# A change to a kernel

A Trainium2 kernel in Tile. Each change is traced through the code before it is run; then its result is given, and at the end why.

## The inputs

From the reference program:

~~~python
D_MODEL = 1024
BATCH = 1
SEQ = 256
DEPTH = 1
DEC_BATCH = 1
DEC_SEQ = 32
PAST_LEN = 256
CHUNK = 64
A_HEADS = 4
A_HEAD_DIM = 256
A_WIDTH = A_HEADS * A_HEAD_DIM
B_HEADS = 8
B_HEAD_DIM = 128
B_WIDTH = B_HEADS * B_HEAD_DIM
IDX_HEADS = 8
IDX_DIM = 64
TOPK_MAX = 256
Q_BLOCK = 16
N_BUCKETS = 32
MAX_DISTANCE = 128
LN_EPS = 1e-5
HEAD_NORM_EPS = 1e-6
DN_ALPHA = (2 * DEPTH) ** 0.25
DN_BETA = (8 * DEPTH) ** -0.25
COL_SIZES = (A_WIDTH, A_WIDTH, A_WIDTH, A_WIDTH, A_WIDTH, A_HEADS, A_HEADS,
             B_WIDTH, B_WIDTH, B_WIDTH, B_WIDTH, IDX_HEADS * IDX_DIM, IDX_DIM, IDX_HEADS,
             D_MODEL, D_MODEL)
IN_COLS = sum(COL_SIZES)
kernel_name = 'hybrid_mlstm_dsa_stream_step'
_drawn_inputs = setup_inputs
def setup_inputs(seed: int = 0) -> dict:
    key = jax.random.key(seed)
    ks = jax.random.split(key, 20)
    nrm = lambda i, shape: jax.random.normal(ks[i], shape, jnp.float32)
    return {
        'x_prompt': nrm(0, (BATCH, SEQ, D_MODEL)),
        'x_sample': nrm(1, (DEC_BATCH, DEC_SEQ, D_MODEL)),
        'cache_k': nrm(2, (DEC_BATCH, PAST_LEN, B_HEADS, B_HEAD_DIM)),
        'cache_v': nrm(3, (DEC_BATCH, PAST_LEN, B_HEADS, B_HEAD_DIM)),
        'cache_idx_k': nrm(4, (DEC_BATCH, PAST_LEN, IDX_DIM)),
        'state_C': nrm(5, (DEC_BATCH, A_HEADS, A_HEAD_DIM, A_HEAD_DIM)) * 0.1,
        'state_n': nrm(6, (DEC_BATCH, A_HEADS, A_HEAD_DIM)) * 0.5,
        'state_m': nrm(7, (DEC_BATCH, A_HEADS)),
        'w_in': nrm(8, (D_MODEL, IN_COLS)) * (D_MODEL ** -0.5),
        'b_gates': jnp.concatenate([0.1 * nrm(9, (A_HEADS,)),
                                    jnp.linspace(3.0, 6.0, A_HEADS, dtype=jnp.float32) + 0.01 * nrm(10, (A_HEADS,))]),
        'a_norm_g': 1.0 + 0.01 * nrm(11, (A_WIDTH,)),
        'w_out_a': nrm(12, (A_WIDTH, D_MODEL)) * (A_WIDTH ** -0.5) * DN_BETA,
        'w_out_b': nrm(13, (B_WIDTH, D_MODEL)) * (B_WIDTH ** -0.5) * DN_BETA,
        'w_o': nrm(14, (D_MODEL, D_MODEL)) * (D_MODEL ** -0.5) * DN_BETA,
        'rel_bias': 0.2 * nrm(15, (N_BUCKETS, B_HEADS)),
        'ln_g': 1.0 + 0.01 * nrm(16, (D_MODEL,)),
        'ln_b': 0.01 * nrm(17, (D_MODEL,)),
    }
def setup_inputs(seed=0):
    import zlib
    import numpy as np
    out = dict(_drawn_inputs(seed))
    spreads = {}
    factors = {'cache_k': 4.35,
     'cache_v': 3.473,
     'cache_idx_k': 3.929,
     'a_norm_g': 8.0,
     'w_out_b': 2.891,
     'rel_bias': 8.0,
     'ln_g': 5.714,
     'ln_b': 5.743}
    for name, (base, spread) in spreads.items():
        noise = np.random.default_rng([zlib.crc32(name.encode()), seed]).standard_normal(out[name].shape)
        drawn = base * np.exp(spread * noise) if base else spread * noise
        out[name] = __import__('jax').numpy.asarray(drawn.astype(out[name].dtype))
    for name, factor in factors.items():
        out[name] = (out[name] * factor).astype(out[name].dtype)
    return out
~~~

## The kernel

This version passes the check below. Parts that the changes do not touch are left out, as marked.

~~~python
from collections import defaultdict
from contextlib import ExitStack
import numpy as np
import concourse.bass as bass
import concourse.tile as tile
from concourse import mybir
from concourse._compat import with_exitstack
F32 = mybir.dt.float32
F32R = mybir.dt.float32r
BF = mybir.dt.bfloat16
AF = mybir.ActivationFunctionType
OP = mybir.AluOpType
AX = mybir.AxisListType
PSUM = bass.MemoryType.PSUM
DRAM = bass.MemoryType.DRAM
D = 1024
TP = 256
TS = 32
T = TP + TS
KT = D // 128
AH, AD = 4, 256
BH, BD = 8, 128
IH, ID = 8, 64
CHUNK = 64
WARM = 15
MID = 4
FIRST = 5
LATE = 5
CROW = 272
LEAD = T + 128 * FIRST
CALM = 8
PAST = 256
ALPHA = 2.0 ** 0.25
LN_EPS = 1e-5
HEAD_EPS = 1e-6
NREL = 416
REL0 = 287
RUNS = (8, 12, 16, 23, 32, 46, 64, 91)
MASK = -1e30
NOT_ADMISSIBLE = -3.0e38
TAKEN = -3.39e38
TAKEN_LIMIT = -3.2e38
SIZES = [("qa", 1024), ("ka", 1024), ("va", 1024), ("oa", 1024), ("za", 1024), ("ia", 4), ("fa", 4),
         ("qb", 1024), ("kb", 1024), ("vb", 1024), ("zb", 1024), ("qi", 512), ("ki", 64), ("wi", 8),
         ("ga", 1024), ("gb", 1024)]
START = {}
_o = 0
for _n, _s in SIZES:
    START[_n] = _o
    _o += _s
def tile_order():
    order = [("sm", 0)] + [("qi", j) for j in range(4)]
    for h in range(BH):
        order += [("qb", h), ("kb", h)]
        if h == 3:
            order += [("vb", j) for j in range(8)]
    for h in range(AH):
        for n in ("qa", "ka"):
            order += [(n, 2 * h), (n, 2 * h + 1)]
    order += [("va", j) for j in range(8)]
    order += [("zb", j) for j in range(8)]
    for h in range(AH):
        for j in (2 * h, 2 * h + 1):
            order += [("oa", j), ("za", j)]
    for j in range(8):
        order += [("gb", j), ("wb", j)]
    for j in range(8):
        order += [("ga", j), ("wa", j)]
    order += [("wo", k) for k in range(KT)]
    return order
ORDER = tile_order()
NT = len(ORDER)
POS = {t: i for i, t in enumerate(ORDER)}
def ap_of(t, offset, dims):
    return bass.AP(tensor=t.tensor, offset=t.offset + offset, ap=dims)
@with_exitstack
def body(ctx, tc, a, o):
    nc = tc.nc
    pe, act, dve, pool, sp = nc.tensor, nc.scalar, nc.vector, nc.gpsimd, nc.sync
    P = ctx.enter_context(tc.tile_pool(name="keep", bufs=1))
    ps = ctx.enter_context(tc.tile_pool(name="ps", bufs=1, space=PSUM))
    dr = ctx.enter_context(tc.tile_pool(name="dr", bufs=1, space=DRAM))
    ctx.enter_context(tc.manual_schedule())
    def sb(name, shape, dt=F32, tag=None, bufs=1):
        return P.tile(shape, dt, name=name, tag=tag or name, bufs=bufs)
    def bank(name, n=512):
        return ps.tile([128, 512], F32, name=name, tag="side", bufs=6)
    jobs = defaultdict(list)
    procs = []
    def at(slot, fn, *args):
        jobs[slot].append((fn, args))
    def start(slot, gen):
        at(slot, procs.append, gen)
    quads = tuple(slice(32 * i, 32 * i + 32) for i in range(4))
    def carry(out, turned, rows):
        for i in rows:
            for k in range(4):
                pool.tensor_copy(out(quads[k], quads[i]), turned(quads[i], quads[k]))
    store, lazy, masked = {}, {}, []
    stage = {}
    split = {}
    high = set()
    loaded = set()
    def load_tile(t):
        if t >= NT or t in loaded:
            return
        loaded.add(t)
        stage[t] = sb(f"wst{t}", [128, KT * 128], tag="wst", bufs=8)
        sp.dma_start(stage[t], a["w"][:, t - FIRST])
    def pair(name):
        if name == NT - 1:
            own = sb("wown", [128, 2, KT * 128], F32R, tag="a1")
            return own[:, 0], own[:, 1]
        return (sb(f"wh{name}", [128, KT * 128], F32R, tag="wh", bufs=4),
                sb(f"wl{name}", [128, KT * 128], F32R, tag="wl", bufs=4))
    def split_hi(t):
        if t >= NT or t in high:
            return
        load_tile(t)
        split[t] = pair(t)
        act.copy(split[t][0], stage[t])
        high.add(t)
    def split_lo(t):
        if t >= NT:
            return
        wh, wl = split[t]
        dve.tensor_tensor(wl, stage[t], wh.bitcast(F32), OP.subtract)
    xh = sb("xh", [128, KT, T], F32R)
    xl = sb("xl", [128, KT, T], F32R)
    wp = bank("warm_p")
    ones = nc.const_aps.tensor(1.0, (128, 256), BF)
    def keep_warm(n):
        for _ in range(n):
            pe.matmul(wp[:, :256], lhsT=ones[:, :128], rhs=ones, start=True, stop=True)
    keep_warm(WARM)
    early = sb("early", [128, 2064], tag="v1l")
    bms = early[:, 512:1088].rearrange("p (g t) -> p g t", g=2)
    kiT = early[:, 1088:1376]
    cki = early[:, 1376:1632]
    early2 = sb("early2", [8, NREL + 40], tag="vaT")
    rtab, rbt = early2[:, 0:NREL], early2[:, NREL:]
    lead = [sb(f"wst_k{k}", [128, KT * 128], tag="wst", bufs=8) for k in range(KT)]
    cut = T + 128
    mid = cut + 256
    sp.dma_start(lead[0][:, 0:cut], a["first"][:, 0, 0:cut])
    act.dma_start(lead[0][:, cut:mid], a["first"][:, 0, cut:mid])
    act.dma_start(lead[0][:, mid:LEAD], a["first"][:, 0, mid:])
    sp.dma_start(lead[1][:, 0:T], a["first"][:, 1, 0:T])
    sp.dma_start(lead[1][:, T:LEAD], a["first"][:, 1, T:])
    for k in range(2, KT):
        sp.dma_start(lead[k][:, 0:LEAD], a["first"][:, k])
    whf = sb("whf", [128, 256], F32R, tag="a1")
    leads = []
    for k in range(KT):
        raw = lead[k]
        act.copy(xh[:, k], raw[:, 0:T])
        dve.tensor_tensor(xl[:, k], raw[:, 0:T], xh[:, k].bitcast(F32), OP.subtract)
        if k == 0:
            leads.append(([raw[:, T:LEAD]], None))
            continue
        wh, wl = pair(f"_k{k}")
        c = 256 if k == 1 else 0
        if c:
            dve.tensor_copy(whf, raw[:, T:T + c])
        act.copy(wh[:, c:LEAD - T], raw[:, T + c:LEAD])
        for part, cols in ((whf, slice(0, c)), (wh, slice(c, LEAD - T))):
            if cols.stop:
                own = slice(T + cols.start, T + cols.stop)
                dve.tensor_tensor(wl[:, cols], raw[:, own], part[:, cols].bitcast(F32), OP.subtract)
        leads.append(([whf, wh] if c else [wh], wl))
    for t in range(FIRST, FIRST + 3):
        load_tile(t)
    cst = sb("cst", [128, TS + 12])
    sp.dma_start(cst, a["cst"])
    smask, small, bz, ang = cst[:, 0:TS], cst[0:4, TS:TS + 3], cst[:, TS + 3:TS + 4], cst[:, TS + 4:TS + 12]
    load_tile(FIRST + 3)
    sp.dma_start(rbt, a["rel_bias"])
    load_tile(FIRST + 4)
    sp.dma_start(cki, ap_of(a["cache_idx_k"], 0, [[0, 2], [PAST, 64], [1, PAST]]))
    def bias_table():
        r = rtab
        row = dr.tile([8, 384], F32, name="rrow")
        rows = dr.tile([8, 320], F32, name="rrows")
        scr = dr.tile([128, 8, 384], F32, name="rscr")
        scs = dr.tile([TS, 8, 320], F32, name="rscs")
        pool.tensor_copy(r[:, REL0 - 7:REL0 + 1], rbt[:, 32:40])
        pool.tensor_copy(r[:, REL0 + 1:REL0 + 8], rbt[:, 17:24])
        for i, n in enumerate(RUNS):
            end = RUNS[i + 1] if i < 7 else 288
            pool.tensor_copy(r[:, REL0 - end + 1:REL0 - n + 1], rbt[:, 8 + i:9 + i].to_broadcast([8, end - n]))
            end = min(end, 129)
            pool.tensor_copy(r[:, REL0 + n:REL0 + end], rbt[:, 24 + i:25 + i].to_broadcast([8, end - n]))
            if i == 3:
                yield
        yield
        sp.dma_start(row, r[:, REL0 - 255:REL0 + 129])
        sp.dma_start(rows, r[:, 0:320])
        yield
        yield
        for c in range(0, 128, 64):
            sp.dma_start(scr[c:c + 64], ap_of(row, 0, [[0, 64], [1, 8 * 384]]))
            yield
        sp.dma_start(scs, ap_of(rows, 0, [[0, TS], [1, 8 * 320]]))
        yield
        yield
        yield
        bm = sb("bm", [128, 8, 384], tag="a5")
        store["bm"] = bm
        sp.dma_start(bm[:, :, 0:256], ap_of(scr, 127, [[8 * 384 - 1, 128], [384, 8], [1, 256]]))
        yield
        for i in range(4):
            sp.dma_start(bms[32 * i:32 * i + 32],
                         ap_of(scs, i * 320 + 31, [[8 * 320 - 1, TS], [4 * 320, 2], [1, T]]))
        yield
        yield
        pool.tensor_copy(bm[:, :, 256:384], bm[:, :, 128:256])
    start(8, bias_table())
    wn = sb("wn", [128, 8])
    wp0 = sb("wp0", [128, 4])
    ws = sb("ws", [128, 2])
    gnat = sb("gnat", [128, 2, 3, 4])
    gns = sb("gns", [128, 3])
    wms = sb("wms", [128, TS])
    decb = sb("decb", [128, 4])
    qscale = sb("qscale", [128, 4, TS])
    wsb = sb("wsb", [128, 4, TS])
    wmat = sb("wmat", [128, 4, 384])
    def evac_small(p):
        sm = early[:, 1632:1920]
        store["sm"] = sm
        act.copy(sm, p[:, :T])
        at(cur[0] + 1, small_parts)
    def small_parts():
        sm = store["sm"]
        act.copy(kiT[0:64], sm[0:64])
        dve.tensor_copy(kiT[64:128], sm[0:64])
        act.copy(kih, kiT[:, :TP])
        dve.tensor_tensor(kil, kiT[:, :TP], kih.bitcast(F32), OP.subtract)
        at(cur[0] + 3, sample_keys)
        gt = sb("gt", [4, 7, T], tag="stC")
        ig = gt[:, 0]
        store["gt"] = gt
        store["ig"] = ig
        act.activation(ig, sm[64:68], AF.Identity, bias=small[:, 0:1])
        start(cur[0] + 1, gates())
        procs.append(index_weights())
        at(cur[0] + 3, lambda: sp.dma_start(o["idx_k"], kiT[0:64]))
    def sample_keys():
        for c, keys in ((slice(0, PAST), cki), (slice(PAST, T), kiT[:, TP:T])):
            act.copy(ksh[:, c], keys)
            dve.tensor_tensor(ksl[:, c], keys, ksh[:, c].bitcast(F32), OP.subtract)
    def index_weights():
        store["rows"] = dr.tile([36, T], F32, name="rwi")
        sp.dma_start(store["rows"], store["sm"][64:100])
        rows = store["rows"][4:12]
        yield
        sp.dma_start(wn, ap_of(rows, 128, [[1, 128], [T, 8], [1, 1]]))
        for e in range(2):
            sp.dma_start(wp0[64 * e:64 * e + 64], ap_of(rows, e * T + 64, [[1, 64], [2 * T, 4], [1, 1]]))
        yield
        for i in range(4):
            sp.dma_start(ws[32 * i:32 * i + 32], ap_of(rows, 2 * i * T + TP, [[1, TS], [T, 2], [1, 1]]))
        c8 = float(np.float32(IH ** -0.5))
        for w in (wn, wp0):
            dve.tensor_scalar(w, w, c8, ID ** -0.5, op0=OP.mult, op1=OP.mult)
        yield
        dve.tensor_scalar(ws, ws, c8, ID ** -0.5, op0=OP.mult, op1=OP.mult)
    def gates():
        ig = store["ig"]
        t = [store["gt"][:, 2 + i] for i in range(4)]
        ones = store["gt"][:, 6]
        pool.memset(store["gt"][:, 5:7], 1.0)
        g9 = sb("g9", [128, 5, 9])
        z, e, f, q, r = (g9[:, i] for i in range(5))
        yield
        sp.dma_start(z, ap_of(store["rows"], 32 * T, [[9, 128], [1, 9]]))
        yield
        yield
        dve.tensor_scalar(z, z, bz, None, op0=OP.add)
        dve.scalar_tensor_tensor(f, z, -1.0, z, op0=OP.mult, op1=OP.max)
        yield
        act.activation(e, f, AF.Exp, scale=-1.0)
        yield
        dve.tensor_scalar(f, e, 2.0, None, op0=OP.add)
        dve.reciprocal(f, f)
        dve.tensor_mul(f, f, e)
        dve.tensor_mul(q, f, f)
        dve.tensor_scalar(r, q, 1.0 / 17.0, None, op0=OP.mult)
        yield
        for k in range(7, 0, -1):
            dve.scalar_tensor_tensor(r, r, 1.0 / (2 * k + 1), q, op0=OP.add, op1=OP.mult)
        yield
        dve.scalar_tensor_tensor(r, r, 1.0, f, op0=OP.add, op1=OP.mult)
        dve.tensor_scalar(z, z, 0.0, None, op0=OP.min)
        dve.scalar_tensor_tensor(z, r, -2.0, z, op0=OP.mult, op1=OP.add)
        lrow = dr.tile([128, 9], F32, name="rlf")
        sp.dma_start(lrow, z)
        yield
        yield
        lf = t[1]
        sp.dma_start(lf, ap_of(lrow, 0, [[T, 4], [1, T]]))
        yield
        yield
        b, m = t[0], t[2]
        dve.tensor_tensor_scan(b[:, :TP], ones[:, :TP], lf[:, :TP], 0.0, op0=OP.mult, op1=OP.add)
        dve.tensor_tensor_scan(b[:, TP:], ones[:, TP:], lf[:, TP:], 0.0, op0=OP.mult, op1=OP.add)
        yield
        dve.tensor_tensor_scan(m[:, :TP], lf[:, :TP], ig[:, :TP], 0.0, op0=OP.add, op1=OP.max)
        dve.tensor_tensor_scan(m[:, TP:], lf[:, TP:], ig[:, TP:], small[:, 2:3], op0=OP.add, op1=OP.max)
        yield
        gt = store["gt"]
        g, emn, wst, u, tail = (gt[:, i] for i in (0, 1, 2, 3, 5))
        ums, dec = tail[:, 0:TS], tail[:, TS:TS + 1]
        dve.tensor_sub(g, ig, b)
        dve.tensor_sub(u, b, m)
        dve.tensor_scalar(ums, u[:, TP:], small[:, 2:3], None, op0=OP.add)
        m_out = sb("m_out", [4, 2])
        dve.tensor_copy(m_out[:, 0:1], m[:, TP - 1:TP])
        dve.tensor_copy(m_out[:, 1:2], m[:, T - 1:T])
        at(cur[0] + 3, lambda: sp.dma_start(o["m"], m_out))
        yield
        act.activation(emn, m, AF.Exp, scale=-1.0)
# ... lines 323 to 327 left out
        rows = dr.tile([6, 4, T], F32, name="rgate")
# ... lines 329 to 332 left out
        for bl in range(2):
            sp.dma_start(gnat[:, bl].rearrange("p q h -> p (q h)"), ap_of(rows, 128 * bl, [[1, 128], [T, 12], [1, 1]]))
        yield
        for q in range(3):
            sp.dma_start(gns[:, q:q + 1], ap_of(rows, 4 * q * T + TP, [[T, 4], [1, TS], [1, 1]]))
        sp.dma_start(wms, ap_of(rows, 12 * T + TP, [[T, 4], [0, TS], [1, TS]]))
        yield
        sp.dma_start(qscale, ap_of(rows, 20 * T, [[0, 128], [T, 4], [1, TS]]))
        sp.dma_start(wsb, ap_of(rows, 8 * T + TP, [[0, 128], [T, 4], [1, TS]]))
        sp.dma_start(decb, ap_of(rows, 20 * T + TS, [[0, 128], [T, 4], [1, 1]]))
        sp.dma_start(wmat[:, :, 0:256], ap_of(rows, 12 * T, [[0, 128], [T, 4], [1, TP]]))
        yield
        yield
# ... lines 346 to 362 left out
    def evac_qi(j, p):
        half = (slice(0, 64), slice(64, 128))
        parts = [(e, slice(t0, t1), slice(c, c + t1 - t0))
                 for e, t0, t1, c in ((0, 64, 128, 128), (0, 128, 256, 0), (1, 64, 256, 192))]
        for e, new, c in parts:
            act.copy(qst[half[e], j, c], p[half[e], new])
        for e in range(2):
            act.copy(qis[half[e], e, j], p[half[e], TP:T])
        for e, new, c in parts:
            own, other = half[e], half[1 - e]
            dve.tensor_tensor(qst[other, j, c], p[own, new], qst[own, j, c].bitcast(F32), OP.subtract)
        for e in range(2):
            own, other = half[e], half[1 - e]
            dve.tensor_tensor(qis[other, e, j], p[own, TP:T], qis[own, e, j].bitcast(F32), OP.subtract)
    def index():
# ... lines 378 to 380 left out
        for j in range(IH // 2):
            p = [bank(f"ix{j}{e}") for e in range(2)]
            both = p[1][:, 256:384]
            pe.matmul(both, lhsT=qst[:, j, 128:256].bitcast(F32), rhs=kiT[:, 0:128], start=True, stop=True)
            for e in range(2):
                for k in (kih, kil):
                    pe.matmul(p[e][:, 0:256], lhsT=qst[:, j, 256 * e:256 * e + 128], rhs=k, start=(k is kih), stop=(k is kil))
            for e in range(2):
                h = 2 * j + e
# ... lines 390 to 392 left out
                for c, w in ((slice(0, 256), wn[:, h:h + 1]), (slice(256, 384), wp0[:, j:j + 1]))[:1 + e]:
                    if j == 0 and (e == 0 or c.start):
                        dve.tensor_scalar(acc[:, c], r[:, c], w, None, op0=OP.mult)
                    else:
                        dve.scalar_tensor_tensor(acc[:, c], r[:, c], w, acc[:, c], op0=OP.mult, op1=OP.add)
            yield
            if j == 1:
                q = [bank(f"ixs{par}") for par in range(2)]
                for par in range(2):
                    for k in (ksh, ksl):
                        pe.matmul(q[par][:, :T], lhsT=qis[:, par].rearrange("p i t -> p (i t)"), rhs=k,
                                  start=(k is ksh), stop=(k is ksl))
                for par in range(2):
                    dve.tensor_scalar(srel[par], q[par][:, :T], 0.0, ws[:, par:par + 1], op0=OP.max, op1=OP.mult)
                dve.tensor_tensor(srel[0], srel[0], srel[1], OP.add)
            if j == 2:
                act.copy(accs[0:64], srel[0][64:128])
                pool.tensor_tensor(accs[0:64], accs[0:64], srel[0][0:64], OP.add)
            if j == 3:
                act.copy(srel[1][0:32], accs[32:64])
                pool.tensor_tensor(accs[0:32], accs[0:32], srel[1][0:32], OP.add)
            yield
        for i in range(1, 4):
            act.copy(accs[32 * i:32 * i + 32], accs[0:32])
        odd = sb("odd", [128, 384], tag="lg", bufs=3)
        dve.tensor_copy(odd[64:128, 0:128], acc[0:64, 256:384])
# ... lines 419 to 421 left out
        for r in range(9):
# ... lines 423 to 430 left out
            yield
        bm = store["bm"]
        dve.memset(acc[0:64, 256:256 + 64], TAKEN)
        dve.memset(acc[0:64, 256 + 64:384], NOT_ADMISSIBLE)
# ... lines 435 to 441 left out
        for h in range(0, 8, 2):
            dve.tensor_tensor(bm[:, h:h + 2], bm[:, h:h + 2], mk[:, None, :].to_broadcast([128, 2, 384]), OP.add)
            masked.extend((h, h + 1))
            yield
    qbT = sb("qbT", [128, 8, T], tag="a1")
    kbT = sb("kbT", [128, 8, T], tag="a2")
    vn = sb("vn", [128, 2, D], tag="a6")
# ... lines 449 to 451 left out
    def load_cache_k():
        lazy["ckT"] = sb("ckT", [128, 8, PAST], tag="a4")
        sp.dma_start(lazy["ckT"], a["cache_k"])
# ... lines 455 to 457 left out
    def two_parts(name, src, hi_tag, lo_tag, bufs=1):
        hi, lo = (sb(f"{name}{n}", list(src.shape), F32R, tag=t, bufs=bufs) for n, t in (("h", hi_tag), ("l", lo_tag)))
        act.copy(hi, src)
        dve.tensor_tensor(lo, src, hi.bitcast(F32), OP.subtract)
        return hi, lo
    def three(out, lh, ll, rh, rl, first=True, last=True):
        pe.matmul(out, lhsT=lh, rhs=rh, start=first, stop=False)
        pe.matmul(out, lhsT=lh, rhs=rl, start=False, stop=False)
        pe.matmul(out, lhsT=ll, rhs=rh, start=False, stop=last)
    def sample_logits():
        two = range(2)
        lazy["as"] = q = [bank(f"as{g}") for g in two]
        for c, keys in ((slice(0, 256), lazy["ckT"]), (slice(256, T), kbT[:, :, TP:T])):
            for g in two:
                for i in range(4):
                    h = 4 * g + i
                    pe.matmul(q[g][32 * i:32 * i + 32, c], lhsT=qbT[:, h, TP:T], rhs=keys[:, h], start=True, stop=True)
    def attn_sample():
        while "sample" not in masked:
# ... lines 477 to 506 left out
        for g in two:
            for b in range(3):
                for i in range(4):
                    c = slice(128 * (4 * g + i), 128 * (4 * g + i) + 128)
                    pe.matmul(q[g][32 * i:32 * i + 32, 0:128],
                              lhsT=pts[:, g, 128 * b + 32 * i:128 * b + 32 * i + 32],
                              rhs=cv[:, b, c] if b < 2 else vs[:, g], start=(b == 0), stop=(b == 2))
        on, turned = (sb(f"on{i}", [128, 2, 128], tag="ba", bufs=2) for i in range(2))
        for g in two:
            act.copy(on[:, g], q[g][:, 0:128])
        yield
        for g in two:
            dve.transpose(turned[:, g], on[:, g])
        rows = dr.tile([2, 128, 128], F32, name="rout")
# ... lines 521 to 523 left out
        for i in range(4):
            sp.dma_start(obT[quads[i], :, TP:T], ap_of(rows, 32 * i, [[128, 32], [32 * 128, 8], [1, 32]]))
    def attn(h):
        while h not in masked:
            yield
        bm = store["bm"]
        qh, ql = two_parts(f"q{h}", qbT[:, h, 128:256], "qph", "qpl")
        kh, kl = two_parts(f"k{h}", kbT[:, h, 0:256], "kph", "kpl")
        yield
        q = bank(f"al{h}")
        pe.matmul(q[:, 256:384], lhsT=qbT[:, h, 0:128], rhs=kbT[:, h, 0:128], start=True, stop=True)
        three(q[:, 0:256], qh, ql, kh, kl)
        lg = sb(f"lg{h}", [128, 384], tag="lg", bufs=3)
# ... lines 537 to 559 left out
        ph, pl = (sb(f"pt{n}{h}", [128, 256], F32R, tag="hn", bufs=2) for n in "hl")
        act.copy(ph, ptf[:, 0:256])
        dve.tensor_tensor(pl, ptf[:, 0:256], ph.bitcast(F32), OP.subtract)
        yield
        c = slice(128 * h, 128 * h + 128)
        q = bank(f"av{h}")
        three(q[:, 0:256], vh, vl, ph, pl, last=False)
        pe.matmul(q[:, 128:256], lhsT=vn[:, 1, c], rhs=pt, start=False, stop=True)
        act.copy(obT[:, h, 0:TP], q[:, 0:TP])
    qaT = sb("qaT", [128, 8, T], tag="a3")
    kaT = sb("kaT", [128, 8, T])
    def load_states():
        lazy["stC"] = sb("stC", [128, 4, 2, 257])
        sp.dma_start(lazy["stC"], a["state_C"])
    def load_state():
        lazy["v1h"] = sb("v1h", [128, AH, 2, 258], F32R, tag="cv")
        lazy["v1l"] = sb("v1l", [128, AH, 2, 258], F32R, tag="v1l")
        pool.memset(lazy["v1h"][:, :, :, 256:258].bitcast(F32), 1.0)
        pool.memset(lazy["v1l"][:, :, :, 256:258].bitcast(F32), 0.0)
    at(POS["zb", 7], load_state)
    at(POS["ka", 5], load_states)
    def mlstm(h):
# ... lines 582 to 586 left out
        GT = lazy["GT"]
# ... lines 588 to 590 left out
        for kd in range(2):
            pe.matmul(s[:, 256:384], lhsT=kaT[:, 2 * h + kd, 128:256], rhs=qaT[:, 2 * h + kd, 128:256],
                      start=(kd == 0), stop=(kd == 1))
        sw = sb(f"sw{h}", [128, 384], tag="sw", bufs=2)
# ... lines 595 to 597 left out
        swl = sb(f"swl{h}", [128, 384], F32R, tag="lg", bufs=3)
        act.copy(swh, sw)
        dve.tensor_tensor(swl, sw, swh.bitcast(F32), OP.subtract)
        v1h, v1l = lazy["v1h"][:, h], lazy["v1l"][:, h]
        v = lazy["va"][:, :, 256 * h:256 * h + 256]
        act.copy(v1h[:, :, 0:256], v)
        dve.tensor_tensor(v1l[:, :, 0:256], v, v1h[:, :, 0:256].bitcast(F32), OP.subtract)
        yield
        yield
        num = [bank(f"n{h}{b}") for b in range(2)]
        for lb, c, sb_ in ((0, 0, 0), (1, 128, 0), (1, 256, 1)):
            first, last = sb_ == 0, sb_ == lb
            c = slice(c, c + 128)
            pe.matmul(num[lb][:, :258], lhsT=swh[:, c], rhs=v1h[:, sb_], start=first, stop=False)
            pe.matmul(num[lb][:, :258], lhsT=swh[:, c], rhs=v1l[:, sb_], start=False, stop=False)
            pe.matmul(num[lb][:, :258], lhsT=swl[:, c], rhs=v1h[:, sb_], start=False, stop=last)
        hn = yield from head_norm(h, num, gnat[:, :, 1, h], tag="hn", bufs=2)
        yield
        turned = qaT[:, d, 0:TP] if h < 2 else sb(f"ht{h}", [128, 2, 256], tag="kw", bufs=2)
        for b in range(2):
            dve.transpose(turned[:, b], hn[:, b])
# ... lines 619 to 621 left out
        for _ in range(4):
            yield
        while "state_done" not in store or cur[0] <= POS["za", 2 * h + 1] + 1:
            yield
        bah, bal = branch_a()
# ... lines 627 to 631 left out
        for vb in range(2):
            j = 2 * h + vb
            act.copy(bah[:, j, :TP], ba[vb])
            dve.tensor_tensor(bal[:, j, :TP], ba[vb], bah[:, j, :TP].bitcast(F32), OP.subtract)
    def k_natural():
        for h in range(AH):
            k = kaT[:, 2 * h:2 * h + 2, 0:TP]
            turned = sb(f"kn{h}", [128, 2, TP], tag="kw", bufs=2)
            for i in range(2):
                dve.transpose(turned[:, i], k[:, i])
            turned = turned.rearrange("p d (b k) -> p b d k", b=2)
            kn = k.rearrange("p b (d k) -> p b d k", d=2)
            for i in range(4):
                carry(lambda p, c: kn[p, :, :, c], lambda p, c: turned[p, :, :, c], (i,))
                yield
    homes = (("hn", "kw"), ("hn", "kw"), ("lg", "lg", "lg", "sw"), ("sw", "ba", "ba", "qs"))
    rings = {"hn": 2, "kw": 2, "lg": 3, "sw": 2, "ba": 2, "qs": 1}
    def k_weighted(h):
        tags = homes[h]
        tiles = [sb(f"kx{h}{i}", [128, 512 // (len(tags) // 2)], F32R, tag=t, bufs=rings[t]) for i, t in enumerate(tags)]
        if len(tags) == 2:
            tiles = [t[:, 256 * b:256 * b + 256] for t in tiles for b in range(2)]
        kwh, kwl = lazy["kw", h] = tiles[:2], tiles[2:]
        for b in range(2):
            k = kaT[:, 2 * h + b, 0:TP]
            act.activation(kwh[b], k, AF.Identity, scale=gnat[:, b, 2, h:h + 1])
            dve.scalar_tensor_tensor(kwl[b], k, gnat[:, b, 2, h:h + 1], kwh[b].bitcast(F32),
                                     op0=OP.mult, op1=OP.subtract)
    def state_prompt(h):
# ... lines 661 to 663 left out
        for kd in range(2):
            g = 2 * h + kd
            p = (bank(f"c{h}{kd}") if g in (2, 3, 4, 7) else
                 ps.tile([128, 512], F32, name=f"c{h}{kd}", tag="proj", bufs=2))
            k = slice(128 * kd, 128 * kd + 128)
            for b in range(2):
                pe.matmul(p[:, :258], lhsT=kwh[b][:, k], rhs=v1h[:, b], start=(b == 0), stop=False)
                pe.matmul(p[:, :258], lhsT=kwh[b][:, k], rhs=v1l[:, b], start=False, stop=False)
                pe.matmul(p[:, :258], lhsT=kwl[b][:, k], rhs=v1h[:, b], start=False, stop=(b == 1))
            act.copy(oc[:, kd, 0:257], p[:, :257])
            if h == AH - 1:
                act.dma_start(o["C_prompt"][:, h, kd:kd + 1], oc[:, kd:kd + 1])
        if h < AH - 1:
            (act if h == 2 else sp).dma_start(o["C_prompt"][:, h], oc)
    def branch_a():
        if "bah" not in lazy:
            lazy["bah"] = sb("bah", [128, 8, T], F32R, tag="a1")
            lazy["bal"] = sb("bal", [128, 8, T], F32R, tag="a6")
        return lazy["bah"], lazy["bal"]
# ... lines 683 to 703 left out
    def load_values():
        va = sb("va", [128, 9 * 256], tag="vaT")
        lazy["va"], lazy["vas"] = va[:, 0:2 * D].rearrange("p (b c) -> p b c", b=2), va[:, 2 * D:]
        def blocks(tile, count, column):
            return ap_of(lazy["vrows"], tile * 128 * T + column, [[T, 32], [32 * T, count], [1, 32]])
        for h in range(AH):
            sp.dma_start(lazy["vas"][quads[h]].rearrange("p (n c) -> p n c", c=32), blocks(2 * h, 8, TP))
        for i in range(8):
            sp.dma_start(lazy["va"][quads[i % 4], i // 4].rearrange("p (n c) -> p n c", c=32), blocks(0, 32, 32 * i))
    def mlstm_sample():
# ... lines 714 to 728 left out
        dve.memset(v1[:, 256:258], 1.0)
        act.copy(v1[:, 0:256], lazy["vas"])
        yield
        yield
# ... lines 733 to 738 left out
        for h in range(AH):
            for kd in range(2):
                pe.matmul(s[quads[h]], lhsT=k3[:, 2 * h + kd], rhs=q3[:, 2 * h + kd], start=(kd == 0), stop=(kd == 1))
        for kd in range(2):
            for h in range(AH):
                pe.matmul(num[quads[h], :257], lhsT=qs[:, 2 * h + kd], rhs=stC[:, h, kd], start=(kd == 0), stop=False)
        p = [bank(f"cs{h}") for h in range(AH)]
        for kd in range(2):
            c = slice(256 * kd, 256 * kd + 256)
            for h in range(AH):
                pe.matmul(p[h][:, c], lhsT=kw[quads[h], 128 * kd:128 * kd + 128], rhs=v1[quads[h], 0:256],
                          start=True, stop=True)
        for h in range(AH):
            dve.tensor_tensor(sw[quads[h], quads[h]], s[quads[h]], wms[quads[h]], OP.mult)
        def added(h):
            dve.scalar_tensor_tensor(stC[:, h, :, 0:256], stC[:, h, :, 0:256], decb[:, h:h + 1],
                                     p[h].rearrange("p (d c) -> p d c", d=2), op0=OP.mult, op1=OP.add)
        yield
        pe.matmul(num[:, :257], lhsT=sw, rhs=v1[:, :257], start=False, stop=True)
        added(0)
        added(1)
# ... lines 760 to 772 left out
        yield
        store["state_done"] = True
        at(cur[0] + 2, lambda: sp.dma_start(o["C_sample"], stC))
        while cur[0] <= POS["za", 7] + 6:
# ... lines 777 to 784 left out
        GT = lazy["GT"]
# ... lines 786 to 791 left out
        for vb in range(2):
            act.copy(bah[:, vb:8:2, TP:T], ba[:, vb])
            dve.tensor_tensor(bal[:, vb:8:2, TP:T], ba[:, vb], bah[:, vb:8:2, TP:T].bitcast(F32), OP.subtract)
    mhalf = sb("mhalf", [128, 3])
    at(20, lambda: dve.memset(mhalf, -0.5))
    tiny = sb("tiny", [128, 1])
    def load_sigmoid():
        act.activation(tiny, mhalf[:, 0:1], AF.Sigmoid)
        yield
    tmp_sig = {}
    def halves(hi, lo, j, v):
        act.copy(lazy[hi][:, j], v)
        dve.tensor_tensor(lazy[lo][:, j], v, lazy[hi][:, j].bitcast(F32), OP.subtract)
    def evac(t, p):
# ... lines 806 to 808 left out
        q = p[:, :T]
        if n == "sm":
            evac_small(p)
        elif n == "qi":
            evac_qi(j, p)
        elif n == "qb":
            act.copy(qbT[:, j], q)
        elif n == "kb":
            act.copy(kbT[:, j], q)
            if j == BH - 1:
                at(t + 3, lambda: sp.dma_start(o["k"], kbT))
        elif n == "vb":
            act.copy(kaT[:, j], q)
            dve.transpose(qaT[:, j], kaT[:, j])
            if j % 2:
# ... lines 824 to 827 left out
            if j == KT - 1:
# ... lines 829 to 831 left out
                for g in range(2):
                    at(t + 9, lambda g=g: sp.dma_start(
                        ap_of(o["v"], TP * D + 512 * g, [[128, 4], [D, TS], [1, 128]]), vs[:, g]))
        elif n == "qa":
            act.copy(qaT[:, j], q)
        elif n == "ka":
            act.mul(kaT[:, j], q, AD ** -0.5)
        elif n == "va":
            raw, turned = (sb(f"va{i}{j}", [128, T], tag="sg", bufs=3) for i in "rt")
            act.copy(raw, q)
            dve.transpose(turned, raw)
            if j == 0:
                lazy["vrows"] = dr.tile([KT, 128, T], F32, name="vrows")
# ... lines 845 to 883 left out
    def moving(n):
        if n == "wb":
            return lazy["bbh"], lazy["bbl"]
        if n == "wa":
            return lazy["bah"], lazy["bal"]
        return xh, xl
    def product(t, side):
# ... lines 891 to 893 left out
            side()
            natural(t, 1)
            return None
        h, l = moving(n)
        wh, wl = split.pop(t)
        p = out_bank(t)
        for k in range(KT):
            if k == MID:
                side()
            c = slice(128 * k, 128 * k + 128)
            pe.matmul(p[:, :T], lhsT=wh[:, c], rhs=h[:, k], start=(k == 0), stop=False)
            pe.matmul(p[:, :T], lhsT=wh[:, c], rhs=l[:, k], start=False, stop=False)
            pe.matmul(p[:, :T], lhsT=wl[:, c], rhs=h[:, k], start=False, stop=(k == KT - 1))
        return p
    def natural(t, rows, columns=(0, 1)):
        k = t - POS["wo", 0]
        if k == 0:
            lazy["yp", rows] = [bank(f"yn{rows}{c}") for c in range(2 if rows < 2 else 1)]
        wh, wl = split[t] if rows < 2 else (None, None)
        h, l = lazy["mxh"], lazy["mxl"]
        first, last = k == 0, k == KT - 1
        three_ = ((h, wh), (h, wl), (l, wh))
        if rows < 2:
            r = slice(128 * rows, 128 * rows + 128)
            for c in columns:
                p = lazy["yp", rows][c]
                c = slice(512 * c, 512 * c + 512)
                for i, (x, w) in enumerate(three_):
                    pe.matmul(p, lhsT=x[:, k, r], rhs=w[:, c], start=first and i == 0, stop=last and i == 2)
            return
        p, = lazy["yp", rows]
        for q in range(4):
            pe.matmul(p[32 * q:32 * q + 32, 0:256], lhsT=lazy["mxs"][:, k], rhs=stage[t][:, 256 * q:256 * q + 256],
                      start=first, stop=last)
    def out_bank(t):
        if t < FIRST:
            return bank(f"pj{t}")
        return ps.tile([128, 512], F32, name=f"pj{t}", tag="proj", bufs=2)
    def first_products():
        p = [out_bank(t) for t in range(FIRST)]
        for k, (wh, wl) in enumerate(leads):
            raw = lead[0][:, 0:T]
            for w, x in ((wh, raw),) if k == 0 else ((wh, xh[:, k]), (wh, xl[:, k]), ([wl], xh[:, k])):
                for t in range(FIRST):
                    new = slice(CHUNK if ORDER[t][0] == "qi" else 0, T)
                    part = w[0] if t < 2 else w[-1]
                    pe.matmul(p[t][:, new], lhsT=part[:, 128 * t:128 * t + 128], rhs=x[:, new],
                              start=(k == 0), stop=(k == KT - 1 and w[0] is wl))
        return p
    def load_tail():
        lazy["xn"] = sb("xn", [128, 2, D], tag="vaT")
        sq = sb("sq", [128, 4, 256], tag="stC")
        lazy["zs"], lazy["gs"], lazy["bs"], lazy["xs"] = (sq[:, i] for i in range(4))
        lazy["bst"] = sb("bst", [128, 2, 2, 6], tag="sg", bufs=3)
        lazy["bss"] = sb("bss", [128, 4, 6])
        sp.dma_start(lazy["xn"], a["x_nat"][0:TP].rearrange("(b p) c -> p b c", p=128))
        sp.dma_start(lazy["xs"], ap_of(a["x_nat"], TP * D, [[256, 4], [D, TS], [1, 256]]))
    def load_affine():
        lazy["z"] = sb("z_", [128, 2, D], tag="xl")
        gb = sb("lngb", [128, 2, D], tag="xh")
        lazy["g"], lazy["b"] = gb[:, 0], gb[:, 1]
        sp.dma_start(gb, ap_of(a["ln_gb"], 0, [[0, 128], [D, 2], [1, D]]))
        for i, n in enumerate("gb"):
            sp.dma_start(lazy[n + "s"], ap_of(a["ln_gb"], D * i, [[256, 4], [0, TS], [1, 256]]))
    at(POS["ga", 3], load_tail)
    at(POS["wo", 0], load_affine)
    def statistics(b, r, records):
        mv = sb(f"mv{b}", [128, 2])
        nr = sb(f"nr{b}", [128, 2])
        dve.bn_aggr(mv[r], records)
        dve.tensor_scalar(mv[r, 1:2], mv[r, 1:2], LN_EPS, None, op0=OP.add)
        pool.tensor_tensor(nr[r, 1:2], mv[r, 1:2], mhalf[r, 0:1], OP.pow)
        return mv, nr
    def finish():
        z, zs, bst, bss = lazy["z"], lazy["zs"], lazy["bst"], lazy["bss"]
        g, be = lazy["g"], lazy["b"]
        def residual(b, c):
            half = slice(512 * c, 512 * c + 512)
            dve.scalar_tensor_tensor(z[:, b, half], lazy["xn"][:, b, half], ALPHA, lazy["yp", b][c],
                                     op0=OP.mult, op1=OP.add)
            dve.bn_stats(bst[:, b, c], z[:, b, half])
        def centred(b):
            mv, nr = statistics(b, slice(0, 128), bst[:, b].rearrange("p a b -> p (a b)"))
            dve.scalar_tensor_tensor(z[:, b], z[:, b], mv[:, 0:1], g, op0=OP.subtract, op1=OP.mult)
            return nr[:, 1:2]
        def scaled(b, rs):
            for c in (slice(0, 512), slice(512, 1024)):
                dve.scalar_tensor_tensor(z[:, b, c], z[:, b, c], rs, be[:, c], op0=OP.mult, op1=OP.add)
        def put(b, c):
            c = slice(512 * c, 512 * c + 512)
            sp.dma_start(o["y"][128 * b:128 * b + 128, c], z[:, b, c])
        late = range(NT - LATE, NT)
        lazy["oc"] = sb("oc_all", [128, AH, 2, CROW], tag="a6")
# ... lines 987 to 992 left out
        for rows in range(2):
# ... lines 994 to 1009 left out
        dve.scalar_tensor_tensor(zs, zs, nr[:, 1:2], lazy["bs"], op0=OP.mult, op1=OP.add)
        sp.dma_start(ap_of(o["y"], TP * D, [[256, 4], [D, TS], [1, 256]]), zs)
        residual(0, 1)
        rs = centred(0)
# ... lines 1014 to 1032 left out
        start(POS["za", 2 * h + 1] - 2, mlstm(h))
    start(POS["zb", 0], mlstm_sample())
    start(POS["zb", 0], load_sigmoid())
    start(POS["gb", 3], k_natural())
    for h in range(AH):
        at(POS["ga", 4] + h, k_weighted, h)
    cur = [0]
    def side():
        for fn, args in jobs.pop(cur[0], []):
            fn(*args)
        for g in list(procs):
            if next(g, StopIteration) is StopIteration:
                procs.remove(g)
    first = first_products()
    for t in (FIRST, FIRST + 1):
        split_hi(t)
        split_lo(t)
    split_hi(FIRST + 2)
    held = {FIRST: (0, 1), FIRST + 1: (2,), FIRST + 2: (3,), FIRST + 3: (4,)}
    for t in range(FIRST, NT - LATE):
        cur[0] = t
        for i in range(FIRST, t + 10):
            load_tile(i)
        if FIRST < t < CALM:
            evac(t - 1, prev)
        for i in held.get(t, ()):
            evac(i, first[i])
        if t < CALM:
            split_hi(t + 3)
        split_lo(t + 2)
        if t >= CALM:
            evac(t - 1, prev)
            split_hi(t + 3)
        prev = product(t, side)
    finish()
    assert not procs and not jobs, (procs, jobs)
def constants():
    i = np.arange(TS)
    s, l = np.meshgrid(i, i, indexing="ij")
    return np.tile(np.where(s > l, MASK, 0.0), (4, 1)).astype(np.float32)
def pack_weights(x, w_in, w_out_a, w_out_b, w_o):
    first = np.zeros((128, KT, LEAD), np.float32)
    first[:, :, :T] = x.T.reshape(KT, 128, T).transpose(1, 0, 2)
    w = np.zeros((128, NT, KT, 128), np.float32)
    for t, (n, j) in enumerate(ORDER):
        if n == "sm":
            cols = ((0, "ki", 64), (64, "ia", 4), (68, "wi", 8), (96, "fa", 4))
            for at, src, size in cols:
                w[:, t, :, at:at + size] = (w_in[:, START[src]:START[src] + size]
                                            .reshape(KT, 128, size).transpose(1, 0, 2))
            continue
        if n == "wo":
            w[:, t] = w_o[128 * j:128 * j + 128].reshape(128, KT, 128)
            continue
        if n in START:
            src, c = w_in, START[n] + 128 * j
        else:
            src, c = {"wa": w_out_a, "wb": w_out_b}[n], 128 * j
        w[:, t] = src[:, c:c + 128].reshape(KT, 128, 128).transpose(1, 0, 2)
    first[:, :, T:] = w[:, :FIRST].transpose(0, 2, 1, 3).reshape(128, KT, 128 * FIRST)
    return first, np.ascontiguousarray(w[:, FIRST:]).reshape(128, NT - FIRST, KT * 128)
def kernel(x_prompt, x_sample, cache_k, cache_v, cache_idx_k, state_C, state_n, state_m,
           w_in, b_gates, a_norm_g, w_out_a, w_out_b, w_o, rel_bias, ln_g, ln_b):
    import concourse.bacc as bacc
    from concourse.bass_utils import run_bass_kernel_spmd
    f = lambda v: np.asarray(v)
    c = np.ascontiguousarray
    x = np.concatenate([f(x_prompt)[0], f(x_sample)[0]], axis=0)
    bg = f(b_gates)
    small = np.zeros((128, 3), np.float32)
    small[:4] = np.stack([bg[:4], bg[4:], f(state_m)[0]], axis=1)
    cst = np.concatenate([constants(), small, np.repeat(bg[4:], 32)[:, None], f(a_norm_g).reshape(8, 128).T], axis=1)
    rb = f(rel_bias).T
    st = np.concatenate([f(state_C)[0], f(state_n)[0][:, :, None]], axis=2)
    first, w = pack_weights(x, f(w_in), f(w_out_a), f(w_out_b), f(w_o))
    ins = {
        "first": first,
        "w": w,
        "x_nat": x,
        "cst": c(cst),
        "rel_bias": c(np.concatenate([rb, rb[:, 7::-1]], axis=1)),
        "cache_idx_k": c(f(cache_idx_k)[0].T),
        "cache_k": c(f(cache_k)[0].transpose(2, 1, 0)),
        "cache_v": c(f(cache_v)[0].reshape(2, 128, D).transpose(1, 0, 2)),
        "state_C": c(st.reshape(4, 2, 128, 257).transpose(2, 0, 1, 3)),
        "ln_gb": np.stack([f(ln_g), f(ln_b)]),
    }
    outs = {"y": (T, D), "k": (128, 8, T), "v": (T, D), "idx_k": (64, T),
            "C_prompt": (128, 4, 2, CROW), "C_sample": (128, 4, 2, 257), "m": (4, 2)}
    nc = bacc.Bacc("TRN2", target_bir_lowering=False, num_devices=1, dynamic_dma_scratch_size=1024)
    arrays, a, o = {}, {}, {}
    for name, v in ins.items():
        arrays["in_" + name] = v
        a[name] = nc.dram_tensor("in_" + name, v.shape, mybir.dt.from_np(v.dtype), kind="ExternalInput").ap()
    for name, shape in outs.items():
        o[name] = nc.dram_tensor("out_" + name, shape, F32, kind="ExternalOutput").ap()
    with tile.TileContext(nc) as tc:
        body(tc, a, o)
    r = run_bass_kernel_spmd(nc, [arrays], core_ids=[0]).results[0]
# ... lines 1132 to 1134 left out
    v = r["v"].reshape(T, BH, BD)
    ki = r["idx_k"].T
    cp = r["C_prompt"][..., :257].transpose(1, 2, 0, 3).reshape(4, 256, 257)
    cs = r["C_sample"].transpose(1, 2, 0, 3).reshape(4, 256, 257)
    m = r["m"]
    return tuple(c(t[None]) for t in (
        y[:TP], y[TP:], k[:TP], v[:TP], ki[:TP], cp[:, :, :256], cp[:, :, 256], m[:, 0],
        k[TP:], v[TP:], ki[TP:], cs[:, :, :256], cs[:, :, 256], m[:, 1]))
~~~

## The check

Each version is built for the chip and then run in the instruction-level simulator with its race detector on. The run must end, and the outputs must be finite and agree with the reference within bounds. A version can fail by a data race, a semaphore race, a deadlock, NaN or inf, wrong values, a read of memory that it has not written, or a refusal by the build. The simulator fills memory that was never written with NaN and refuses most reads of bytes that still belong to an earlier tile. Tile gives a tile its slot at its first write; tiles of one tag take their slots in the order in which the code first writes them, while other ready work may be reordered; a deadlock over slots is found when the kernel is built.

## Change 1, to the kernel above

~~~diff
--- before.py
+++ after.py
@@ -29,6 +29,7 @@
 CROW = 272
 LEAD = T + 128 * FIRST
 CALM = 8
+SMALL = 100
 PAST = 256
 ALPHA = 2.0 ** 0.25
 LN_EPS = 1e-5
@@ -149,7 +150,7 @@
     sp.dma_start(lead[1][:, T:LEAD], a["first"][:, 1, T:])
     for k in range(2, KT):
         sp.dma_start(lead[k][:, 0:LEAD], a["first"][:, k])
-    whf = sb("whf", [128, 256], F32R, tag="a1")
+    whfs = sb("whf", [128, 2, 256], F32R, tag="a1")
     leads = []
     for k in range(KT):
         raw = lead[k]
@@ -159,8 +160,9 @@
             leads.append(([raw[:, T:LEAD]], None))
             continue
         wh, wl = pair(f"_k{k}")
-        c = 256 if k == 1 else 0
+        c = 256 if k < 3 else 0
         if c:
+            whf = whfs[:, k - 1]
             dve.tensor_copy(whf, raw[:, T:T + c])
         act.copy(wh[:, c:LEAD - T], raw[:, T + c:LEAD])
         for part, cols in ((whf, slice(0, c)), (wh, slice(c, LEAD - T))):
@@ -937,7 +939,8 @@
                 for t in range(FIRST):
                     new = slice(CHUNK if ORDER[t][0] == "qi" else 0, T)
                     part = w[0] if t < 2 else w[-1]
-                    pe.matmul(p[t][:, new], lhsT=part[:, 128 * t:128 * t + 128], rhs=x[:, new],
+                    rows = SMALL if t == 0 else 128
+                    pe.matmul(p[t][:rows, new], lhsT=part[:, 128 * t:128 * t + rows], rhs=x[:, new],
                               start=(k == 0), stop=(k == KT - 1 and w[0] is wl))
         return p
     def load_tail():
~~~

### Trace

1. The hunks, in order.
 - A constant `SMALL = 100` is added.
 - `whf` [128,256] becomes `whfs` [128,2,256], F32R, tag "a1".
 - `c = 256 if k < 3 else 0`, with `whf = whfs[:, k - 1]` inside `if c:`. This touches `wh`/`wl` of k=2 and the DVE/ACT split of the copy.
 - `first_products`: `rows = SMALL if t == 0 else 128`. Output is `p[t][:rows, new]` and the stationary operand is `part[:, 128*t:128*t+rows]`. This touches PSUM tile `pj0` (tag "side", 6 slots).

2. Space for `whfs`. It takes 2*256*4 = 2048 bytes per partition. Tag "a1" is sized by its largest tile, `qbT`, at 8*288*4 = 9216 bytes (`wown` is 8192). The pool does not grow.

3. The loop over k.
 - k=0 does `continue` before reaching `whf`.
 - k=1: c=256 and `whf = whfs[:,0]`. DVE copies raw columns 288..543 and ACT copies `wh[:, 256:640]`.
 - k=2: the same with `whfs[:,1]`.
 - k=3: c=0, so `whf` still names the k=2 view. Is that stale view used? The first part has `slice(0, 0)`, and `if cols.stop:` skips it; `leads` gets `[wh]`. Closed.
 - `leads` for k=1 holds the view object itself, so rebinding the name does not change it.

4. Is the unwritten `wh_k2[:, 0:256]` read?
 - `part = w[0] if t < 2 else w[-1]`: t=0,1 read `whf` only within columns 0..255, and t=2..4 read `wh` columns 256..639. Those columns are all written.
 - For the third product `w = [wl]`, and `wl` gets columns 0..255 from `whf` and 256..639 from `wh`, all 640.
 - `whfs[:,0]` and `[:,1]` are disjoint and each is written before its subtract and matmul. The F32R output of `dve.tensor_copy` is the same kind of write that k=1 had.
 - The next "a1" tile, `qbT`, is first written by `act.copy(qbT[:, j], q)`, and Tile gives the slot after the accessors of `whfs`. Closed.

5. The narrowed matmul.
 - For t=0 the stationary operand is `part[:, 0:100]`, the moving operand has 288 columns, and the output is `p[0][0:100, 0:288]`, starting at partition 0 within one bank. Legal shapes.
 - Which columns of "sm" carry data? `pack_weights` fills 0..63 (ki), 64..67 (ia), 68..75 (wi) and 96..99 (fa). The last useful row is 99, so 100 loses no value.
 - All twenty-two passes over k (one for k=0, three for each of k=1..7) use the same 100 rows, so no matmul of `first_products` writes rows 100..127 of `pj0`.
 - The Trainium skill's PSUM page says that on the inactive partitions of a written quadrant the written bit is set but the data are untouched. So rows 100..127 get no value, not even zero.

6. Who reads `pj0`?
 - `held` has `FIRST: (0, 1)`, so at t=5 `evac(0, first[0])` runs. Its printed branch is `if n == "sm": evac_small(p)`; three lines at the head of `evac` are left out.
 - `evac_small` runs `act.copy(sm, p[:, :T])`, with `sm = early[:, 1632:1920]`. `p` is the `[128, 512]` tile from `bank`, so this copy reads 128 partitions by 288 columns. The diff does not change it.
 - Rows 100..127, 28 rows of 288 columns, are therefore read without a write under the name `pj0`. Before the change the zero weight columns wrote zeros there.

7. Could an earlier tile have filled these bytes?
 - Tag "side" has 6 slots. `warm_p` is the first tile written, and `pj0`..`pj4` come next, so `pj0` normally takes a slot never used.
 - If it took the slot of `warm_p`, `keep_warm` writes only `wp[:, :256]`. Rows 100..127 of columns 256..287 stay unwritten, and the other columns would hold an earlier tile's bytes. The read is bad either way.

8. Is the bad data used downstream? `small_parts` reads `sm[0:64]` and `sm[64:68]`, and `index_weights` sends `store["sm"][64:100]`. The printed consumers stop at row 99, so no output would be spoiled by them. That does not excuse the ACT read itself, which takes in the unwritten rows on every run.

9. Remaining tiles: t=1..4 keep 128 rows. For t=1..4 ("qi") the columns 0..63 were already skipped, and `evac_qi` reads `p` from column 64 on. Unaffected.

10. Weighing. The `whfs` part closes in steps 2 to 4. The narrowed product leaves 28 PSUM rows of `pj0` unwritten while `act.copy(sm, p[:, :T])` still takes all 128. This is met on every schedule, at the first evacuation, before any value could differ. The forecast is a read of never-written memory; NaN in `sm[100:128]` would be only its consequence.

Verdict before the run: it reads memory that it has not written, or goes out of bounds (chance of passing: 5 in 100).

### Result

The version read memory that it had not written, or went out of bounds.

~~~text
RuntimeError: Attempt to read data for psum tensor pj0_192 (id: 2) accessed memory that's partially uninitialized
~~~

## Trying a fix

Step 6 found this fault: the message's `pj0_192` is the tile `pj0` of `out_bank(0)`, whose rows 100 to 127 no narrowed matmul writes, while `act.copy(sm, p[:, :T])` reads all 128. The copy has to stop at `SMALL` rows, which keeps the narrowed product.

~~~diff
--- before.py
+++ after.py
@@ -231,5 +231,5 @@
         sm = early[:, 1632:1920]
         store["sm"] = sm
-        act.copy(sm, p[:, :T])
+        act.copy(sm[:SMALL], p[:SMALL, :T])
         at(cur[0] + 1, small_parts)
     def small_parts():
~~~

The copy now reads exactly the 100 rows and 288 columns that the matmuls write. The printed readers of `sm` take rows 0 to 67 and 64 to 99, so none meets the unwritten rest. No tile or slot count changes. What remains is a left-out reader of `sm` beyond row 99, or a second fault in the `whfs` split that this read hid; both look unlikely. Chance of passing: 93 in 100.

The patched version passed the check.

The pass confirms that the narrowed read of `pj0` clears the message and that the `whfs` split runs beside it, though no run tested that split alone; the patched version was not run on a chip. The patch cures the fault, adds no ordering and gives up no part of the change. No printed line shows another place to mend. That no left-out line needs a row of `sm` past 99 was assumed, and the pass agrees with it.

## Why change 1 failed

The deciding rule, from the message and the simulator's stated behaviour, is that a PSUM read must cover only written bytes, whether or not a later line uses the values. In the passing kernel the full copy was safe because the stationary operand had 128 columns, and the zero weight columns wrote zeros.

On a chip the unpatched copy would move leftover PSUM data, since the Trainium skill's PSUM page says a matmul leaves the data of inactive partitions untouched. No printed consumer would see it.

The trace in hindsight. The forecast before the run was right. Step 6 decided it, setting the unchanged 128-row copy against the 100 rows counted in step 5; both hold. It reached `evac_small` past three left-out lines at the head of `evac`, and the message fits that. Step 7 kept open a reuse of `warm_p`'s slot; the words "partially uninitialized" fit a slot never used. The `whfs` part, closed in steps 2 to 4, is unchanged in the patched version, which passed; the failing run stopped before any output was compared.

To carry over. When a matmul's output is narrowed to fewer partitions, compare every later read of that PSUM tile with the rows still written, including rows whose values nobody uses.
